# A change to a kernel

A Trainium2 kernel in Tile. Each change is traced through the code before it is run; then its result is given, and at the end why.

## The reference

~~~python
import numpy as np
def setup_inputs():
    batch, seq, hidden, n_heads = (16, 512, 768, 12)
    head_dim = hidden // n_heads
    return {'x': np.random.randn(batch, seq, hidden).astype(np.float32), 'weight': np.random.randn(hidden, hidden).astype(np.float32), 'cos': np.random.randn(seq, head_dim).astype(np.float32), 'sin': np.random.randn(seq, head_dim).astype(np.float32), 'n_heads': n_heads}
def reference(x: np.ndarray, weight: np.ndarray, cos: np.ndarray, sin: np.ndarray, n_heads: int) -> np.ndarray:
    batch, seq, hidden = x.shape
    head_dim = hidden // n_heads
    y = np.matmul(x, weight)
    y = y.reshape(batch, seq, n_heads, head_dim)
    y1, y2 = (y[..., :head_dim // 2].copy(), y[..., head_dim // 2:].copy())
    cos_exp = cos[np.newaxis, :, np.newaxis, :].copy()
    sin_exp = sin[np.newaxis, :, np.newaxis, :].copy()
    cos1, cos2 = (cos_exp[..., :head_dim // 2].copy(), cos_exp[..., head_dim // 2:].copy())
    sin1, sin2 = (sin_exp[..., :head_dim // 2].copy(), sin_exp[..., head_dim // 2:].copy())
    out1 = y1 * cos1 - y2 * sin1
    out2 = y2 * cos2 + y1 * sin2
    out = np.concatenate([out1, out2], axis=-1)
    return out.reshape(batch, seq, hidden).astype(np.float32)
import numpy as _np_drawn
_drawn = setup_inputs
def setup_inputs():
    _np_drawn.random.seed(54217700)
    return _drawn()
~~~

## The kernel

This version passes the check below.

~~~python
from contextlib import ExitStack
import numpy as np
import concourse.bass as bass
import concourse.tile as tile
from concourse import mybir
from concourse.bass import ds, ts
from concourse._compat import with_exitstack
FP32 = mybir.dt.float32
FP16 = mybir.dt.float16
MULT = mybir.AluOpType.mult
ADD = mybir.AluOpType.add
class Flow:
    def __init__(self, nc, tc):
        self.nc, self.tc = nc, tc
        self.eng = {
            "pe": nc.tensor, "dve": nc.vector, "act": nc.scalar,
            "pool": nc.gpsimd, "sp": nc.sync,
        }
        self.sems, self.count, self.known, self.order = {}, {}, {}, {}
        self.wrote, self.readby = {}, {}
        self.seen = {e: {} for e in self.eng}
    def sem(self, name):
        if name not in self.sems:
            self.sems[name] = self.tc.alloc_semaphore("f_" + name)
            self.count[name] = 0
        return self.sems[name]
    def do(self, e, make, reads=(), writes=(), dma=None, tick=True, after=0):
        need = {}
        for k in reads:
            for s, v in self.wrote.get(k, {}).items():
                need[s] = max(need.get(s, 0), v)
        for k in writes:
            for d in (self.wrote, self.readby):
                for s, v in d.get(k, {}).items():
                    need[s] = max(need.get(s, 0), v)
        if e == "pe":
            need.pop("pe", None)
            if after:
                need["pe"] = after
        waits = self.settle(e, need)
        for s, v in waits[:-1]:
            self.eng[e].wait_ge(self.sem(s), v)
        i = make(self.eng[e])
        if waits:
            s, v = waits[-1]
            i.wait_op(self.sem(s), v, "sem-ge")
        name, step = (dma, 16) if dma else (e, 1)
        self.sem(name)
        self.order[name] = len(self.order) + sum(self.count.values())
        at = self.count[name] + step
        if tick or dma:
            i.then_inc(self.sems[name], step)
            self.count[name] = at
            self.known[name, at] = dict(self.seen[e])
        for k in reads:
            d = self.readby.setdefault(k, {})
            d[name] = max(d.get(name, 0), at)
        for k in writes:
            self.wrote[k] = {name: at}
            self.readby[k] = {}
        return i
    def settle(self, e, need):
        seen = self.seen[e]
        left = [(s, v) for s, v in need.items() if seen.get(s, 0) < v]
        out = []
        for s, v in left:
            if any(
                (t, u) != (s, v) and self.known.get((t, u), {}).get(s, 0) >= v
                for t, u in left
            ):
                continue
            out.append((s, v))
        for s, v in left:
            seen[s] = max(seen.get(s, 0), v)
            for t, u in self.known.get((s, v), {}).items():
                seen[t] = max(seen.get(t, 0), u)
        return out
    def finish(self, e, keys):
        need = {}
        for k in keys:
            for d in (self.wrote, self.readby):
                for s, v in d.get(k, {}).items():
                    need[s] = max(need.get(s, 0), v)
        need = {s: v for s, v in need.items() if s not in self.eng}
        old = sorted(self.settle(e, need), key=lambda q: -self.order[q[0]])
        for s, v in old[:1] + old[1::2] + old[2::2][::-1]:
            self.eng[e].wait_ge(self.sem(s), v)
@with_exitstack
def kernel_body(
    ctx: ExitStack,
    tc: tile.TileContext,
    x: bass.AP,
    weight: bass.AP,
    cos: bass.AP,
    sin: bass.AP,
    n_heads: int,
    out: bass.AP,
):
    ctx.enter_context(tc.tile_critical(no_gpsimd_drain=True))
    nc = tc.nc
    f = Flow(nc, tc)
    do = f.do
    P = nc.NUM_PARTITIONS
    B, S, H = x.shape
    NH = int(n_heads)
    D = H // NH
    HD = D // 2
    R = 32
    NQ = P // R
    NT = H // (2 * P)
    SB = S // P
    QB = 4
    NG = B * SB // QB
    NTILE = QB * NG
    CHUNKS = [(t, e) for t in range(NT) for e in range(2)]
    LAST = NG - 1
    BLOCKS = {}
    for g in range(5, 14):
        BLOCKS[g, 1] = "pool" if g % 2 == 0 and g >= 4 else "sp"
    BLOCKS[LAST, 1] = "sp"
    def sbuf(name, shape, dt):
        return nc.alloc_sbuf_tensor(name, shape, dt).ap()
    NX, NB, NBH, NC, NCP, NXT, NXP, NOV = 10, 3, 3, 5, 2, 8, 4, 4
    ident = sbuf("ident", [P, P], FP16)
    cold = sbuf("cold", [P, 512], FP16)
    sin_sb = sbuf("sin_sb", [P, SB, D], FP32)
    csn = sbuf("csn", [P, 2, SB, D], FP32)
    w_raw = sbuf("w_raw", [P, NT, 2, H], FP32)
    w_sb = sbuf("w_sb", [P, NT, 2, H], FP16)
    xs_b = [sbuf(f"xs{i}", [P, H], FP32) for i in range(NX)]
    xb_b = [sbuf(f"xb{i}", [P, 2 * H], FP32) for i in range(NB)]
    xh_b = [sbuf(f"xh{i}", [P, 2 * H], FP16) for i in range(NBH)]
    xc_b = [sbuf(f"xc{i}", [P, H], FP16) for i in range(NC)]
    xd_b = [sbuf(f"xd{i}", [P, 2 * H], FP16) for i in range(NCP)]
    xt_b = [sbuf(f"xt{i}", [P, NT, 2, P], FP16) for i in range(NXT)]
    xp_b = [sbuf(f"xp{i}", [P, 2 * H], FP16) for i in range(NXP)]
    tq_mem = sbuf("tq", [P, 6144], FP32)
    w_flat = w_raw.rearrange("p t e n -> p (t e n)")
    W_HOME = [f"wr{t}{h}" for t, h in CHUNKS]
    def products(at, n, lo, hi):
        mem, base, name = (tq_mem, at, "tq") if at < 6144 else (w_flat, at - 6144, "tw")
        keys = {f"{name}{c // 256}" for j in range(2)
                for c in range(base + j * n + lo, base + j * n + hi, 256)}
        v = mem[:, base : base + 2 * n].rearrange("p (j n) -> p j n", j=2)
        return v[:, :, lo:hi], sorted(keys)
    ident32 = w_flat[:, 3072 : 3072 + P]
    HOMES0, HOMES, HOMESL = (0, 1024, 3072, 4096), (6144, 0, 3072), (0, 1024, 2048, 3072, 4096, 5120)
    ov_b = [sbuf(f"ov{i}", [P, QB * H], FP32) for i in range(NOV)]
    py = nc.alloc_psum_tensor("py", [P, 6 * 512], FP32).ap()
    pt2 = nc.alloc_psum_tensor("pt", [P, 2, 512], FP32).ap()
    pt_b = [pt2[:, i] for i in range(2)]
    HP = P // 2
    def ring(name, n, state={}):
        k = state.get((id(f), name), 0)
        state[id(f), name] = k + 1
        return k % n
    def copy(e, o, i_):
        return lambda eng: (
            eng.copy(out=o, in_=i_) if e == "act" else eng.tensor_copy(out=o, in_=i_)
        )
    def where(i):
        g, s = divmod(i, QB)
        return QB * (g // SB) + s, g % SB
    def pair_of(i):
        return i // QB, (i % QB) // 2
    def is_block(i):
        return pair_of(i) in BLOCKS
    xs, xc, xT = {}, {}, {}
    def load(i, e="sp"):
        b, r = where(i)
        k = ring("xs", NX)
        xs[i] = k
        do(e, lambda eng: eng.dma_start(
            out=xs_b[k], in_=x[b].rearrange("(p r) h -> r p h", r=SB)[r]),
            writes=[f"xs{k}"], dma=f"xs{k}")
    def load_quarter(gh, q):
        g, h = gh
        b, r = where(g * QB + 2 * h)
        e = BLOCKS[gh]
        src = x[b : b + 2].rearrange("b (j a r) (q k) -> r q a (b j) k", r=SB, a=R, q=NQ)
        if q == 0:
            xs[gh] = ring("xh", NBH) if e == "pool" else ring("xb", NB)
        k = xs[gh]
        name = f"xh{k}" if e == "pool" else f"xb{k}"
        buf = xh_b[k] if e == "pool" else xb_b[k]
        dst = buf.rearrange("p (j k) -> p j k", j=2 * NQ)
        do(e, lambda eng: eng.dma_start(out=dst[ts(q, R)], in_=src[r, q]),
           writes=[f"{name}q{q}"], dma=name)
    wv = weight.rearrange("(p t e) n -> t e p n", t=NT, e=2)
    def load_w(c, e="sp"):
        t, h = c
        do(e, lambda eng: eng.dma_start(out=w_raw[:, t, h], in_=wv[t, h]),
           writes=[f"wr{t}{h}"], dma=f"ov{t}_0" if h else f"xb{t}")
    def cast_w(c, e):
        t, h = c
        do(e, copy(e, w_sb[:, t, h], w_raw[:, t, h]),
           reads=[f"wr{t}{h}"], writes=[f"w{t}{h}"])
    def cast(i, e):
        k = xs[i]
        c = ring("xc", NC)
        xc[i] = c
        do(e, copy(e, xc_b[c].rearrange("p (t m e) -> p t m e", t=NT, e=2),
                   xs_b[k].rearrange("p (m t e) -> p t m e", t=NT, e=2)),
           reads=[f"xs{k}"], writes=[f"xc{c}"])
    def turn(i, e):
        c = xc[i]
        k = ring("pt", 2)
        z = ring("xt", NXT)
        src = xc_b[c].rearrange("p (t m e) -> p t e m", t=NT, e=2)
        pt = pt_b[k].bitcast(FP16)[:, 0:H].rearrange("p (t e m) -> p t e m", t=NT, e=2)
        for t, h in CHUNKS:
            do("pe", lambda eng: eng.transpose(pt[:, t, h, :], src[:, t, h, :], ident),
               reads=[f"xc{c}", "ident"], writes=[f"pt{k}"], tick=(t, h) == CHUNKS[-1])
        do(e, copy(e, xt_b[z], pt), reads=[f"pt{k}"], writes=[f"xt{z}"])
        xT[i] = (lambda t, h: xt_b[z][:, t, h, :], f"xt{z}")
    def turn_rows(i, e):
        c = xc[i]
        z = ring("xt", NXT)
        src = xc_b[c].rearrange("p (t m e) -> p t e m", t=NT, e=2)
        pts = [pt_b[r].bitcast(FP16)[:, 0 : H // 2].rearrange(
            "p (t e m) -> p t e m", t=NT, e=2) for r in range(2)]
        for t, h in CHUNKS:
            for r in range(2):
                rows = ts(r, HP)
                do("pe", lambda eng: eng.transpose(
                    pts[r][:, t, h, :], src[rows, t, h, :], ident[rows, rows]),
                    reads=[f"xc{c}", "ident"], writes=[f"pt{r}"], tick=(t, h) == CHUNKS[-1])
        do(e, copy(e, xt_b[z].rearrange("p t e (r m) -> p r (t e) m", r=2),
                   pt2.bitcast(FP16)[:, :, 0 : H // 2].rearrange("p r (c m) -> p r c m", m=HP)),
           reads=["pt0", "pt1"], writes=[f"xt{z}"])
        xT[i] = (lambda t, h: xt_b[z][:, t, h, :], f"xt{z}")
    def cast_pair(gh, e="act"):
        k = xs[gh]
        c = ring("xd", NCP)
        xc[gh] = c
        do(e, copy(e, xd_b[c].rearrange("p (t j e) -> p t j e", t=NT, e=2),
                   xb_b[k].rearrange("p (j t e) -> p t j e", t=NT, e=2)),
           reads=[f"xb{k}q{q}" for q in range(NQ)], writes=[f"xd{c}"])
    def turn_pair(gh):
        g, h = gh
        z = ring("xp", NXP)
        dst = xp_b[z].bitcast(FP32)
        if BLOCKS[gh] == "pool":
            k = xs[gh]
            src = xh_b[k].bitcast(FP32).rearrange("p (j t) -> p t j", t=NT)
            rd = [f"xh{k}q{q}" for q in range(NQ)]
        else:
            c = xc[gh]
            src, rd = xd_b[c].bitcast(FP32), [f"xd{c}"]
        v = xp_b[z].rearrange("p (t m e) -> p t e m", t=NT, e=2)
        do("dve", lambda eng: eng.transpose(out=dst, in_=src), reads=rd, writes=[f"xp{z}"])
        for s in (0, 1):
            xT[g * QB + 2 * h + s] = (
                lambda t, e, s=s: v[:, t, e, ts(s, P)], f"xp{z}")
    def units(g):
        if g < LAST:
            at = [0, 512, 1536, 2048, 3072] if g < LAST - 3 else range(0, 3073, 512)
            if g == LAST - 3:
                at = [0, 512, 1536, 2048, 2560, 3072]
            return [(c, z, py[:, c:z], [f"ps{b}" for b in range(c // 512, z // 512)], "pool")
                    for c, z in zip(at, at[1:])]
        u = [(0, 512, py[:, 0:512], ["ps0"], "pool")]
        for e in ("hold", "pool") * 3 + ("pool", "pe", "pool", "dve", "dve"):
            b, c = len(u) % 8, u[-1][1]
            w = 128 if e == "dve" else 256
            home = pt_b[b - 6] if 6 <= b else py[:, ts(b, 512)]
            u.append((c, c + w, home[:, 0:w], [f"pt{b - 6}" if 6 <= b else f"ps{b}"], e))
        return u
    def pieces(g, s):
        out_, lo = [], s * H
        for c0, c1, ps, banks, _ in units(g):
            step = 512 if len(banks) > 1 else c1 - c0
            for k, b in enumerate(banks):
                a, z = max(lo, c0 + k * step), min(lo + H, c0 + (k + 1) * step)
                if a < z:
                    out_.append((a, z, ps[:, a - c0 : z - c0], b))
        return out_
    def mm_piece(i, piece, c, start, stop, tick):
        g, s = divmod(i, QB)
        a, z, ps, bank = piece
        get, key = xT[i]
        t, h = c
        do("pe", lambda eng: eng.matmul(
            ps, get(t, h), w_sb[:, t, h, a - s * H : z - s * H], start=start, stop=stop),
            reads=[key, f"w{t}{h}"], writes=[bank], tick=tick)
    LAG = 1024
    closed = {}
    def walk(pair, r):
        g, h = divmod(pair, 2)
        for bank in ((0, 1, 2) if r == 0 else (2, 0, 1)):
            opens = (r == 0) == (bank < 2)
            lo = h * 1536 + bank * 512
            parts = [(lo, lo + 512)] if bank != 1 else [(lo, lo + 256), (lo + 256, lo + 512)]
            for a, z in parts:
                i = g * QB + a // H
                for c in CHUNKS:
                    yield z - a, (g, i, a, z, r, c, opens,
                                  opens and (a, c) == (lo, CHUNKS[0]),
                                  c == CHUNKS[-1], z == lo + 512)
    def one(g, i, a, z, r, c, opens, start, ends, whole):
        s, rows, (t, h), bank = i % QB, ts(r, HP), c, a // 512
        get, key = xT[i]
        after = closed[g, bank] if not opens and c == CHUNKS[0] else 0
        do("pe", lambda eng: eng.matmul(
            py[:, a:z], get(t, h)[rows], w_sb[rows, t, h, a - s * H : z - s * H],
            start=start, stop=not opens and ends and whole, skip_group_check=True),
            reads=[key, f"w{t}{h}"], writes=[f"ps{bank}"], tick=ends, after=after)
        if ends and whole and opens:
            closed[g, bank] = f.count["pe"]
        if ends and whole and not opens:
            ready.setdefault(g, set()).add(bank)
    ready, roped = {}, set()
    lines = [[], []]
    at = [0, LAG]
    def both(upto):
        while True:
            n = [(at[r], r) for r in (0, 1) if lines[r]]
            if not n or min(n)[0] >= upto:
                return
            r = min(n)[1]
            cols, what = lines[r].pop(0)
            at[r] += cols
            one(*what)
            g = what[0]
            for u in units(g):
                k = g, u[0]
                if k not in roped and {b for b in range(u[0] // 512, u[1] // 512)} <= ready.get(g, set()):
                    roped.add(k)
                    rope(g, u)
    ov_of = {}
    late, after_all, tq_of, held = [], [], [0], []
    def rope(g, u):
        c0, c1, ps, banks, adder = u
        w, r = c1 - c0, g % SB
        nh = w // D
        whole = 0 < g and (g, c0 // 1536) < (LAST - 4, 1)
        if adder == "dve":
            home = xs_b[0][:, 0:512].rearrange("p (j n) -> p j n", j=2)
            tq, keys = home[:, :, c0 % 256 : c0 % 256 + w], ["xs0"]
        elif 0 < g < LAST:
            lo = c0 % 1536
            if lo == 0:
                tq_of[0] = HOMES[ring("tq", len(HOMES))]
            tq, keys = products(tq_of[0], 1536, lo, lo + w)
            if tq_of[0] >= 6144:
                keys = keys + W_HOME
        elif held:
            tq, keys = products(held[0], 512, 256, 512)
        else:
            homes = HOMESL if g else HOMES0
            home = homes[ring(f"tq{g}", len(homes))]
            if adder == "hold":
                held.append(home)
            tq, keys = products(home, 512, 0, 256) if adder == "hold" else products(home, w, 0, w)
        do("dve", lambda eng: eng.tensor_tensor(
            out=tq.rearrange("p j (h d) -> p j h d", d=D),
            in0=ps.rearrange("p (h d) -> p h d", d=D)
            .unsqueeze(1).broadcast_to((P, 2, nh, D)),
            in1=csn[:, :, r, :].unsqueeze(2).broadcast_to((P, 2, nh, D)),
            op=MULT), reads=banks + ["csn"], writes=keys)
        if g not in ov_of:
            ov_of[g] = ring("ov", NOV)
        o = ov_of[g]
        if whole:
            if c0 % 1536 == 0:
                return
            c0, w = c0 - 512, 1536
            tq, keys = products(tq_of[0], 1536, 0, 1536)
        if adder == "hold":
            return
        if adder == "dve":
            if c0 % 256 == 0:
                return
            c0, w, tq = c0 - 128, 256, home
        if held:
            c0, w = c0 - 256, 512
            tq, keys = products(held.pop(), 512, 0, 512)
        def add():
            do(adder, lambda eng: eng.tensor_tensor(
                out=ov_b[o][:, ds(c0, w)].rearrange("p (h t d) -> p h t d", t=2, d=HD),
                in0=tq[:, 0].rearrange("p (h t d) -> p h t d", t=2, d=HD),
                in1=tq[:, 1].rearrange("p (h t d) -> p h t d", t=2, d=HD)[:, :, ::-1, :],
                op=ADD), reads=[q for q in keys if q not in W_HOME], writes=[f"ov{o}c{c}" for c in range(c0, c1, 64)])
        def add_pe():
            halves = tq[:, 0], tq[:, 1].rearrange("p (h t d) -> p h t d", t=2, d=HD)[:, :, ::-1, :]
            ps = py[:, 2048 : 2048 + w]
            for j in range(2):
                do("pe", lambda eng: eng.matmul(ps, ident32, halves[j], start=j == 0, stop=j == 1),
                   reads=keys + ["ident32"], writes=["ps4"], tick=j == 1)
            do("act", copy("act", ov_b[o][:, ds(c0, w)], ps), reads=["ps4"],
               writes=[f"ov{o}c{c}" for c in range(c0, c1, 64)])
        if adder == "pe":
            after_all.append(add_pe)
        elif adder == "dve":
            late.append(add)
        else:
            add()
    def store(g, c0, c1, e):
        o = ov_of[g]
        b, r = where(g * QB)
        s0, s1 = c0 // H, -(-c1 // H)
        dst = out.rearrange("b (p r) h -> r p b h", r=SB)[r, :, b + s0 : b + s1]
        src = ov_b[o].rearrange("p (b h) -> p b h", b=QB)[:, s0:s1]
        if (c1 - c0) % H:
            dst = dst[:, 0, c0 - s0 * H : c1 - s0 * H]
            src = src[:, 0, c0 - s0 * H : c1 - s0 * H]
        do(e, lambda eng: eng.dma_start(out=dst, in_=src),
           reads=[f"ov{o}c{c}" for c in range(c0, c1, 64)],
           dma=f"xs{c0 // 256 % NX}" if (c1 - c0) % H else f"ov{o}_{c0}")
    do("dve", lambda eng: eng.memset(cold, 0.0), writes=["cold"])
    do("pool", lambda eng: eng.memset(ident, 0.0), writes=["ident"])
    do("pool", lambda eng: eng.affine_select(
        out=ident, in_=ident, compare_op=mybir.AluOpType.not_equal, fill=1.0,
        base=0, pattern=[[-1, P]], channel_multiplier=1), writes=["ident"])
    order = [0, 1, "w0", 2, "w1", "w2", 3, "w3", "w4", "w5"]
    for k in order:
        if isinstance(k, int):
            load(k)
        else:
            load_w(CHUNKS[int(k[1])])
    do("sp", lambda eng: eng.dma_start(
        out=csn[:, 0], in_=cos.rearrange("(p r) d -> p r d", r=SB)), writes=["cos"], dma="ov3_0")
    do("sp", lambda eng: eng.dma_start(
        out=sin_sb, in_=sin.rearrange("(p r) d -> p r d", r=SB)), writes=["sin"], dma="ov3_1536")
    fetch, quarters = [], []
    soon = [p for p in sorted(BLOCKS) if BLOCKS[p] == "sp"]
    for i in range(QB, NTILE):
        if soon and i >= max(2, soon[0][0] - 1) * QB:
            quarters += [(soon[0], q) for q in (0, 2, 1, 3)]
            soon.pop(0)
        if not is_block(i):
            fetch.append(i)
            for _ in range(2 if i == QB * (LAST - 1) else 1):
                if quarters:
                    fetch.append(quarters.pop(0))
        elif quarters and quarters[0][0] == pair_of(i):
            fetch.append(quarters.pop(0))
    fetched = [0]
    xs_used, xb_used = [0], [0]
    xs_sent, xb_sent = [4], [0]
    def pump():
        while fetched[0] < len(fetch):
            j = fetch[fetched[0]]
            if isinstance(j, int):
                if xs_sent[0] - xs_used[0] >= NX:
                    return
                load(j)
                xs_sent[0] += 1
            else:
                if j[1] == 0:
                    if xb_sent[0] - xb_used[0] >= NB:
                        return
                    xb_sent[0] += 1
                load_quarter(*j)
            fetched[0] += 1
    WARM = 12
    warmed = [0]
    def warm(k):
        for _ in range(k):
            b = warmed[0] % 6
            do("pe", lambda eng: eng.matmul(
                py[:, ts(b, 512)], cold[:, 0:P], cold, start=True, stop=warmed[0] < WARM - 6),
                reads=["cold"], writes=[f"ps{b}"], tick=False)
            warmed[0] += 1
    def mm0(i, c):
        last = c == CHUNKS[-1]
        ps = pieces(0, i)
        for p in ps:
            a, z, _, bank = p
            stop = last and (z % 512 == 0)
            mm_piece(i, p, c, False, stop, tick=last or p is ps[-1])
    def castx(i, e):
        cast(i, e)
        xs_used[0] += 1
    U0 = units(0)
    warm(9)
    castx(0, "act")
    turn(0, "dve")
    castx(1, "act")
    warm(3)
    turn(1, "dve")
    castx(2, "act")
    cast_w(CHUNKS[0], "dve")
    for i in (0, 1):
        mm0(i, CHUNKS[0])
    turn(2, "act")
    castx(3, "act")
    for c in CHUNKS[1:3]:
        cast_w(c, "dve")
        for i in (0, 1):
            mm0(i, c)
    for c in CHUNKS[:2]:
        mm0(2, c)
    turn(3, "act")
    mm0(2, CHUNKS[2])
    for c in CHUNKS[3:5]:
        cast_w(c, "dve")
        for i in (0, 1, 2):
            mm0(i, c)
    cast_w(CHUNKS[5], "dve")
    do("dve", lambda eng: eng.tensor_copy(
        out=csn[:, 1, :, 0:HD], in_=sin_sb[:, :, HD:D]), reads=["sin"], writes=["csn1"])
    do("dve", lambda eng: eng.tensor_scalar_mul(
        out=csn[:, 1, :, HD:D], in0=sin_sb[:, :, 0:HD], scalar1=-1.0),
        reads=["sin", "csn1", "cos"], writes=["csn"])
    assert not quarters
    pump()
    rows_on = [False]
    state = {"cast": 4, "turn": 4, "bturn": 0, "pool": 0}
    pairs = sorted(BLOCKS)
    pool_pairs = [p for p in pairs if BLOCKS[p] == "pool"]
    def casts(upto, most=NTILE):
        while state["cast"] < min(upto, NTILE) and most > 0:
            most -= 1
            i = state["cast"]
            state["cast"] += 1
            if not is_block(i):
                castx(i, "act")
            elif i % 2 == 0 and BLOCKS[pair_of(i)] == "sp" and pair_of(i) not in xc:
                cast_pair(pair_of(i))
                xb_used[0] += 1
            pump()
    def turns(upto, most=NTILE):
        while state["turn"] < min(upto, NTILE) and most > 0:
            i = state["turn"]
            state["turn"] += 1
            if not is_block(i):
                most -= 1
                (turn_rows if rows_on[0] else turn)(i, "act")
    def bturns(upto):
        while state["bturn"] < len(pairs):
            gh = pairs[state["bturn"]]
            if gh[0] * QB + 2 * gh[1] >= upto:
                return
            turn_pair(gh)
            state["bturn"] += 1
    def pool_loads(upto):
        while state["pool"] < len(pool_pairs):
            gh = pool_pairs[state["pool"]]
            if gh[0] * QB + 2 * gh[1] >= upto:
                return
            for q in (0, 2, 1, 3):
                load_quarter(gh, q)
            state["pool"] += 1
    stores = {}
    for g in range(LAST):
        for h in (0, 2):
            i = QB * (g + 1) + h
            q = (g, h * H, (h + 2) * H, "act")
            if g < 3:
                i += g + 1
            elif g < LAST - 4:
                i += QB + (1 if g in (3, LAST - 5) else 2)
            elif g < LAST - 2:
                i = QB * (LAST - 2) + 2 * (g - LAST + 4) + h // 2
            else:
                q = q[:3] + ("sp",)
            stores.setdefault(i, []).append(q)
    C_AHEAD, T_AHEAD, B_AHEAD, P_AHEAD = 5, 3, 4, 20
    ROWS = QB * LAST - 2
    for i in (0, 1):
        mm0(i, CHUNKS[5])
    rope(0, U0[0])
    rope(0, U0[1])
    mm0(2, CHUNKS[5])
    rope(0, U0[2])
    casts(6)
    for c in CHUNKS[:3]:
        mm0(3, c)
    turns(5)
    for c in CHUNKS[3:5]:
        mm0(3, c)
    turns(6)
    mm0(3, CHUNKS[5])
    rope(0, U0[3])
    casts(8)
    for i in range(QB, NTILE):
        g, s = divmod(i, QB)
        us = units(g)
        done_to = (s + 1) * H
        rows_on[0] = QB <= i <= QB * LAST
        if i == QB * (LAST - 2) + 2:
            cast_pair((LAST, 1))
            xb_used[0] += 1
        if i < ROWS:
            if s % 2 == 0:
                for r in range(2):
                    lines[r].extend(walk(i // 2, r))
            for n in range(1, 4):
                both((i - QB) * 4608 + n * 1536)
                if n == (1 if i > QB else 2):
                    turns(i + T_AHEAD, 1)
        if i == ROWS:
            both(NTILE * 4608)
        for n, p in enumerate(pieces(g, s)) if i >= ROWS else ():
            a, z, _, bank = p
            if n == 1 and i < QB * LAST:
                turns(i + T_AHEAD, 1)
            for c in CHUNKS:
                mm_piece(i, p, c, c == CHUNKS[0], c == CHUNKS[-1],
                         tick=c == CHUNKS[-1])
            for u in us:
                if u[1] == z:
                    rope(g, u)
        bturns(i + (B_AHEAD if i < QB * (LAST - 2) else 9))
        if i == 2 * QB:
            do("pool", lambda eng: eng.tensor_copy(out=ident32, in_=ident),
               reads=["ident"], writes=["ident32", "wr20"])
        turns(i + 1 + (T_AHEAD if i > QB else 2), 1)
        casts(i + 1 + (C_AHEAD if i > QB else 4), 1 + i % 2)
        pool_loads(i + P_AHEAD)
        for q in stores.get(i, ()):
            store(*q)
        if g == LAST:
            if s == 2:
                store(g, 0, H, "sp")
            if s == 3:
                store(g, H, 2 * H, "act")
    nc.gpsimd.drain()
    store(LAST, 2 * H, 2048, "sp")
    store(LAST, 2048, 3 * H, "sp")
    for add in after_all + late:
        add()
    store(LAST, 3 * H, 3 * H + 256, "act")
    store(LAST, 3 * H + 256, 3 * H + 512, "sp")
    store(LAST, 3 * H + 512, 4 * H, "sp")
    f.finish("act", [f"ov{o}c{c}" for o in range(NOV) for c in range(0, QB * H, 64)])
_INS = ['x', 'weight', 'cos', 'sin', 'n_heads']
_OUTS = [((16, 512, 768), 'float32')]
_NUMBERS = {'n_heads': 12}
def kernel(**inputs):
    import numpy as _np
    import concourse.bacc as _bacc
    import concourse.tile as _tile
    from concourse import mybir as _mybir
    from concourse.bass_utils import run_bass_kernel_spmd as _run
    nc = _bacc.Bacc("TRN2", target_bir_lowering=False, num_devices=1)
    arrays, args = {}, []
    for name in _INS:
        if name in _NUMBERS:
            args.append(_NUMBERS[name])
            continue
        a = _np.ascontiguousarray(inputs[name])
        if a.dtype.kind in "iu":
            a = a.astype(_np.int64)
        arrays[f"in_{name}_dram"] = a
        args.append(nc.dram_tensor(f"in_{name}_dram", a.shape, _mybir.dt.from_np(a.dtype), kind="ExternalInput").ap())
    for i, (shape, dtype) in enumerate(_OUTS):
        dt = _mybir.dt.from_np(_np.dtype(dtype))
        args.append(nc.dram_tensor(f"out_{i}_dram", shape, dt, kind="ExternalOutput").ap())
    with _tile.TileContext(nc) as tc:
        kernel_body(tc, *args)
    r = _run(nc, [arrays], core_ids=[0])
    got = tuple(r.results[0][f"out_{i}_dram"] for i in range(len(_OUTS)))
    return got[0]
~~~

## The check

Each version is built for the chip and then run in the instruction-level simulator with its race detector on. The run must end, and the outputs must be finite and agree with the reference within bounds. A version can fail by a data race, a semaphore race, a deadlock, NaN or inf, wrong values, a read of memory that it has not written, or a refusal by the build. The simulator fills memory that was never written with NaN and refuses most reads of bytes that still belong to an earlier tile. Tile gives a tile its slot at its first write; tiles of one tag take their slots in the order in which the code first writes them, while other ready work may be reordered; a deadlock over slots is found when the kernel is built.

## Change 1, to the kernel above

~~~diff
--- before.py
+++ after.py
@@ -109,6 +109,7 @@
     NQ = P // R
     NT = H // (2 * P)
     SB = S // P
+    NEW = B - SB
     QB = 4
     NG = B * SB // QB
     NTILE = QB * NG
@@ -120,17 +121,17 @@
     BLOCKS[LAST, 1] = "sp"
     def sbuf(name, shape, dt):
         return nc.alloc_sbuf_tensor(name, shape, dt).ap()
-    NX, NB, NBH, NC, NCP, NXT, NXP, NOV = 10, 3, 3, 5, 2, 8, 4, 4
+    NX, NB, NBH, NC, NCP, NXT, NXP, NOV = 6, 3, 3, 3, 2, 8, 4, 4
     ident = sbuf("ident", [P, P], FP16)
     cold = sbuf("cold", [P, 512], FP16)
-    sin_sb = sbuf("sin_sb", [P, SB, D], FP32)
-    csn = sbuf("csn", [P, 2, SB, D], FP32)
+    sin_sb = sbuf("sin_sb", [P, 2, 2, D], FP32)
+    csn = sbuf("csn", [P, 2, 2, 4, D], FP32)
     w_raw = sbuf("w_raw", [P, NT, 2, H], FP32)
     w_sb = sbuf("w_sb", [P, NT, 2, H], FP16)
-    xs_b = [sbuf(f"xs{i}", [P, H], FP32) for i in range(NX)]
+    xs_b = [sbuf(f"xs{i}", [P, 2 * H], FP32) for i in range(NX)]
     xb_b = [sbuf(f"xb{i}", [P, 2 * H], FP32) for i in range(NB)]
     xh_b = [sbuf(f"xh{i}", [P, 2 * H], FP16) for i in range(NBH)]
-    xc_b = [sbuf(f"xc{i}", [P, H], FP16) for i in range(NC)]
+    xc_b = [sbuf(f"xc{i}", [P, 2 * H], FP16) for i in range(NC)]
     xd_b = [sbuf(f"xd{i}", [P, 2 * H], FP16) for i in range(NCP)]
     xt_b = [sbuf(f"xt{i}", [P, NT, 2, P], FP16) for i in range(NXT)]
     xp_b = [sbuf(f"xp{i}", [P, 2 * H], FP16) for i in range(NXP)]
@@ -160,32 +161,51 @@
         )
     def where(i):
         g, s = divmod(i, QB)
-        return QB * (g // SB) + s, g % SB
+        return (g, s) if g < NEW else (NEW + s, g - NEW)
     def pair_of(i):
         return i // QB, (i % QB) // 2
     def is_block(i):
         return pair_of(i) in BLOCKS
     xs, xc, xT = {}, {}, {}
+    def by_tile(pr):
+        return pr < 6 or pr >= 2 * NEW
     def load(i, e="sp"):
         b, r = where(i)
-        k = ring("xs", NX)
-        xs[i] = k
+        pr, h = divmod(i, 2)
+        if h == 0:
+            xs[pr] = ring("xs", NX)
+        k = xs[pr]
         do(e, lambda eng: eng.dma_start(
-            out=xs_b[k], in_=x[b].rearrange("(p r) h -> r p h", r=SB)[r]),
-            writes=[f"xs{k}"], dma=f"xs{k}")
+            out=xs_b[k][:, ts(h, H)],
+            in_=x[b].rearrange("(u p v) h -> u v p h", p=P, v=2)[r // 2, r % 2]),
+            writes=[f"xs{k}_{h}"], dma=f"xs{k}_{h}")
+    def load_two(pr, e="sp"):
+        b, r = where(2 * pr)
+        k = xs[pr] = ring("xs", NX)
+        do(e, lambda eng: eng.dma_start(
+            out=xs_b[k], in_=x[b].rearrange("(u p v) h -> u p (v h)", p=P, v=2)[r // 2]),
+            writes=[f"xs{k}_0", f"xs{k}_1"], dma=f"xs{k}_0")
     def load_quarter(gh, q):
         g, h = gh
         b, r = where(g * QB + 2 * h)
         e = BLOCKS[gh]
-        src = x[b : b + 2].rearrange("b (j a r) (q k) -> r q a (b j) k", r=SB, a=R, q=NQ)
         if q == 0:
             xs[gh] = ring("xh", NBH) if e == "pool" else ring("xb", NB)
         k = xs[gh]
         name = f"xh{k}" if e == "pool" else f"xb{k}"
         buf = xh_b[k] if e == "pool" else xb_b[k]
-        dst = buf.rearrange("p (j k) -> p j k", j=2 * NQ)
-        do(e, lambda eng: eng.dma_start(out=dst[ts(q, R)], in_=src[r, q]),
-           writes=[f"{name}q{q}"], dma=name)
+        dst = buf.rearrange("p (j s k) -> p s j k", j=NQ, s=2)[ts(q, R)]
+        if g < NEW:
+            src = x[b].rearrange("(u a w) (q k) -> u q a w k", u=2, a=R, q=NQ)[r // 2, q]
+            do(e, lambda eng: eng.dma_start(
+                out=buf.rearrange("p (w k) -> p w k", w=2 * NQ)[ts(q, R)], in_=src),
+               writes=[f"{name}q{q}"], dma=name)
+            return
+        for s in range(2):
+            src = x[b + s].rearrange(
+                "(u a j v) (q k) -> u v q a j k", u=2, a=R, v=2, q=NQ)[r // 2, r % 2, q]
+            do(e, lambda eng: eng.dma_start(out=dst[:, s], in_=src),
+               writes=[f"{name}q{q}" if s else f"{name}q{q}s"], dma=name)
     wv = weight.rearrange("(p t e) n -> t e p n", t=NT, e=2)
     def load_w(c, e="sp"):
         t, h = c
@@ -196,27 +216,37 @@
         do(e, copy(e, w_sb[:, t, h], w_raw[:, t, h]),
            reads=[f"wr{t}{h}"], writes=[f"w{t}{h}"])
     def cast(i, e):
-        k = xs[i]
-        c = ring("xc", NC)
-        xc[i] = c
+        pr, h = divmod(i, 2)
+        k = xs[pr]
+        if h == 0:
+            xc[pr] = ring("xc", NC)
+        c = xc[pr]
+        do(e, copy(e, xc_b[c].rearrange("p (t m e) -> p t m e", t=NT, e=2)[:, :, ts(h, P)],
+                   xs_b[k][:, ts(h, H)].rearrange("p (m t e) -> p t m e", t=NT, e=2)),
+           reads=[f"xs{k}_{h}"], writes=[f"xc{c}_{h}"])
+    def cast_two(pr, e):
+        k = xs[pr]
+        c = xc[pr] = ring("xc", NC)
         do(e, copy(e, xc_b[c].rearrange("p (t m e) -> p t m e", t=NT, e=2),
                    xs_b[k].rearrange("p (m t e) -> p t m e", t=NT, e=2)),
-           reads=[f"xs{k}"], writes=[f"xc{c}"])
+           reads=[f"xs{k}_0", f"xs{k}_1"], writes=[f"xc{c}_0", f"xc{c}_1"])
+    def turned_from(i):
+        c, h = xc[i // 2], i % 2
+        return (xc_b[c].rearrange("p (t m e) -> p t e m", t=NT, e=2)[:, :, :, ts(h, P)],
+                f"xc{c}_{h}")
     def turn(i, e):
-        c = xc[i]
+        src, from_ = turned_from(i)
         k = ring("pt", 2)
         z = ring("xt", NXT)
-        src = xc_b[c].rearrange("p (t m e) -> p t e m", t=NT, e=2)
         pt = pt_b[k].bitcast(FP16)[:, 0:H].rearrange("p (t e m) -> p t e m", t=NT, e=2)
         for t, h in CHUNKS:
             do("pe", lambda eng: eng.transpose(pt[:, t, h, :], src[:, t, h, :], ident),
-               reads=[f"xc{c}", "ident"], writes=[f"pt{k}"], tick=(t, h) == CHUNKS[-1])
+               reads=[from_, "ident"], writes=[f"pt{k}"], tick=(t, h) == CHUNKS[-1])
         do(e, copy(e, xt_b[z], pt), reads=[f"pt{k}"], writes=[f"xt{z}"])
         xT[i] = (lambda t, h: xt_b[z][:, t, h, :], f"xt{z}")
     def turn_rows(i, e):
-        c = xc[i]
+        src, from_ = turned_from(i)
         z = ring("xt", NXT)
-        src = xc_b[c].rearrange("p (t m e) -> p t e m", t=NT, e=2)
         pts = [pt_b[r].bitcast(FP16)[:, 0 : H // 2].rearrange(
             "p (t e m) -> p t e m", t=NT, e=2) for r in range(2)]
         for t, h in CHUNKS:
@@ -224,7 +254,7 @@
                 rows = ts(r, HP)
                 do("pe", lambda eng: eng.transpose(
                     pts[r][:, t, h, :], src[rows, t, h, :], ident[rows, rows]),
-                    reads=[f"xc{c}", "ident"], writes=[f"pt{r}"], tick=(t, h) == CHUNKS[-1])
+                    reads=[from_, "ident"], writes=[f"pt{r}"], tick=(t, h) == CHUNKS[-1])
         do(e, copy(e, xt_b[z].rearrange("p t e (r m) -> p r (t e) m", r=2),
                    pt2.bitcast(FP16)[:, :, 0 : H // 2].rearrange("p r (c m) -> p r c m", m=HP)),
            reads=["pt0", "pt1"], writes=[f"xt{z}"])
@@ -235,7 +265,7 @@
         xc[gh] = c
         do(e, copy(e, xd_b[c].rearrange("p (t j e) -> p t j e", t=NT, e=2),
                    xb_b[k].rearrange("p (j t e) -> p t j e", t=NT, e=2)),
-           reads=[f"xb{k}q{q}" for q in range(NQ)], writes=[f"xd{c}"])
+           reads=[f"xb{k}q{q}{o}" for q in range(NQ) for o in ("", "s")], writes=[f"xd{c}"])
     def turn_pair(gh):
         g, h = gh
         z = ring("xp", NXP)
@@ -243,15 +273,15 @@
         if BLOCKS[gh] == "pool":
             k = xs[gh]
             src = xh_b[k].bitcast(FP32).rearrange("p (j t) -> p t j", t=NT)
-            rd = [f"xh{k}q{q}" for q in range(NQ)]
+            rd = [f"xh{k}q{q}{o}" for q in range(NQ) for o in ("", "s")]
         else:
             c = xc[gh]
             src, rd = xd_b[c].bitcast(FP32), [f"xd{c}"]
-        v = xp_b[z].rearrange("p (t m e) -> p t e m", t=NT, e=2)
+        v = xp_b[z].rearrange("p (t j s a e) -> p t e s a j", t=NT, j=NQ, s=2, e=2)
         do("dve", lambda eng: eng.transpose(out=dst, in_=src), reads=rd, writes=[f"xp{z}"])
         for s in (0, 1):
             xT[g * QB + 2 * h + s] = (
-                lambda t, e, s=s: v[:, t, e, ts(s, P)], f"xp{z}")
+                lambda t, e, s=s: v[:, t, e, s], f"xp{z}")
     def units(g):
         if g < LAST:
             at = [0, 512, 1536, 2048, 3072] if g < LAST - 3 else range(0, 3073, 512)
@@ -331,8 +361,13 @@
     late, after_all, tq_of, held = [], [], [0], []
     def rope(g, u):
         c0, c1, ps, banks, adder = u
-        w, r = c1 - c0, g % SB
+        w = c1 - c0
         nh = w // D
+        if g >= NEW:
+            u, v = divmod(g - NEW, 2)
+        else:
+            u, v = c0 // 1536, 0
+        mixed = g < NEW and w > 512
         whole = 0 < g and (g, c0 // 1536) < (LAST - 4, 1)
         if adder == "dve":
             home = xs_b[0][:, 0:512].rearrange("p (j n) -> p j n", j=2)
@@ -352,12 +387,18 @@
             if adder == "hold":
                 held.append(home)
             tq, keys = products(home, 512, 0, 256) if adder == "hold" else products(home, w, 0, w)
-        do("dve", lambda eng: eng.tensor_tensor(
-            out=tq.rearrange("p j (h d) -> p j h d", d=D),
-            in0=ps.rearrange("p (h d) -> p h d", d=D)
-            .unsqueeze(1).broadcast_to((P, 2, nh, D)),
-            in1=csn[:, :, r, :].unsqueeze(2).broadcast_to((P, 2, nh, D)),
-            op=MULT), reads=banks + ["csn"], writes=keys)
+        if mixed:
+            make = lambda eng: eng.tensor_tensor(
+                out=tq, in0=ps.unsqueeze(1).broadcast_to((P, 2, w)),
+                in1=csn[:, u].rearrange("p j g d -> p (j g) d")
+                .unsqueeze(2).broadcast_to((P, 8, w // 256, D)), op=MULT)
+        else:
+            make = lambda eng: eng.tensor_tensor(
+                out=tq.rearrange("p j (h d) -> p j h d", d=D),
+                in0=ps.rearrange("p (h d) -> p h d", d=D)
+                .unsqueeze(1).broadcast_to((P, 2, nh, D)),
+                in1=csn[:, u, :, v, :].unsqueeze(2).broadcast_to((P, 2, nh, D)), op=MULT)
+        do("dve", make, reads=banks + ["csnx" if mixed else "csn"], writes=keys)
         if g not in ov_of:
             ov_of[g] = ring("ov", NOV)
         o = ov_of[g]
@@ -397,16 +438,21 @@
             add()
     def store(g, c0, c1, e):
         o = ov_of[g]
-        b, r = where(g * QB)
+        if g < NEW:
+            dst = out[g].rearrange("(u p v) h -> u p (v h)", p=P, v=2)[c0 // (2 * H)]
+            do(e, lambda eng: eng.dma_start(out=dst, in_=ov_b[o][:, c0:c1]),
+               reads=[f"ov{o}c{c}" for c in range(c0, c1, 64)], dma=f"ov{o}_{c0}")
+            return
         s0, s1 = c0 // H, -(-c1 // H)
-        dst = out.rearrange("b (p r) h -> r p b h", r=SB)[r, :, b + s0 : b + s1]
+        u, v = divmod(g - NEW, 2)
+        dst = out.rearrange("b (u p v) h -> u v p b h", p=P, v=2)[u, v, :, NEW + s0 : NEW + s1]
         src = ov_b[o].rearrange("p (b h) -> p b h", b=QB)[:, s0:s1]
         if (c1 - c0) % H:
             dst = dst[:, 0, c0 - s0 * H : c1 - s0 * H]
             src = src[:, 0, c0 - s0 * H : c1 - s0 * H]
         do(e, lambda eng: eng.dma_start(out=dst, in_=src),
            reads=[f"ov{o}c{c}" for c in range(c0, c1, 64)],
-           dma=f"xs{c0 // 256 % NX}" if (c1 - c0) % H else f"ov{o}_{c0}")
+           dma=f"xs{c0 // 256 % NX}_0" if (c1 - c0) % H else f"ov{o}_{c0}")
     do("dve", lambda eng: eng.memset(cold, 0.0), writes=["cold"])
     do("pool", lambda eng: eng.memset(ident, 0.0), writes=["ident"])
     do("pool", lambda eng: eng.affine_select(
@@ -419,33 +465,45 @@
         else:
             load_w(CHUNKS[int(k[1])])
     do("sp", lambda eng: eng.dma_start(
-        out=csn[:, 0], in_=cos.rearrange("(p r) d -> p r d", r=SB)), writes=["cos"], dma="ov3_0")
+        out=csn[:, :, 0, 0:2].rearrange("p u v d -> p u (v d)"),
+        in_=cos.rearrange("(u p v) d -> p u (v d)", p=P, v=2)), writes=["cos"], dma="ov3_0")
     do("sp", lambda eng: eng.dma_start(
-        out=sin_sb, in_=sin.rearrange("(p r) d -> p r d", r=SB)), writes=["sin"], dma="ov3_1536")
+        out=sin_sb.rearrange("p u v d -> p u (v d)"),
+        in_=sin.rearrange("(u p v) d -> p u (v d)", p=P, v=2)), writes=["sin"], dma="ov3_1536")
     fetch, quarters = [], []
     soon = [p for p in sorted(BLOCKS) if BLOCKS[p] == "sp"]
-    for i in range(QB, NTILE):
-        if soon and i >= max(2, soon[0][0] - 1) * QB:
+    for pr in range(2, NTILE // 2):
+        if soon and 2 * pr >= max(2, soon[0][0] - 1) * QB:
             quarters += [(soon[0], q) for q in (0, 2, 1, 3)]
             soon.pop(0)
-        if not is_block(i):
-            fetch.append(i)
-            for _ in range(2 if i == QB * (LAST - 1) else 1):
+        for i in (2 * pr, 2 * pr + 1):
+            if is_block(i):
+                if quarters and quarters[0][0] == pair_of(i):
+                    fetch.append(quarters.pop(0))
+                continue
+            if by_tile(pr):
+                fetch.append(i)
+            elif i % 2 == 0:
+                fetch.append(("two", pr))
+                continue
+            for _ in range(2 if not by_tile(pr) or i == QB * (LAST - 1) else 1):
                 if quarters:
                     fetch.append(quarters.pop(0))
-        elif quarters and quarters[0][0] == pair_of(i):
-            fetch.append(quarters.pop(0))
     fetched = [0]
     xs_used, xb_used = [0], [0]
-    xs_sent, xb_sent = [4], [0]
+    xs_sent, xb_sent = [2], [0]
     def pump():
         while fetched[0] < len(fetch):
             j = fetch[fetched[0]]
-            if isinstance(j, int):
-                if xs_sent[0] - xs_used[0] >= NX:
-                    return
-                load(j)
-                xs_sent[0] += 1
+            if isinstance(j, int) or j[0] == "two":
+                if isinstance(j, tuple) or j % 2 == 0:
+                    if xs_sent[0] - xs_used[0] >= NX:
+                        return
+                    xs_sent[0] += 1
+                if isinstance(j, tuple):
+                    load_two(j[1])
+                else:
+                    load(j)
             else:
                 if j[1] == 0:
                     if xb_sent[0] - xb_used[0] >= NB:
@@ -470,8 +528,11 @@
             stop = last and (z % 512 == 0)
             mm_piece(i, p, c, False, stop, tick=last or p is ps[-1])
     def castx(i, e):
-        cast(i, e)
-        xs_used[0] += 1
+        if by_tile(i // 2):
+            cast(i, e)
+        elif i % 2:
+            cast_two(i // 2, e)
+        xs_used[0] += i % 2
     U0 = units(0)
     warm(9)
     castx(0, "act")
@@ -499,10 +560,14 @@
             mm0(i, c)
     cast_w(CHUNKS[5], "dve")
     do("dve", lambda eng: eng.tensor_copy(
-        out=csn[:, 1, :, 0:HD], in_=sin_sb[:, :, HD:D]), reads=["sin"], writes=["csn1"])
+        out=csn[:, :, 1, 0:2, 0:HD], in_=sin_sb[:, :, :, HD:D]), reads=["sin"], writes=["csn1"])
     do("dve", lambda eng: eng.tensor_scalar_mul(
-        out=csn[:, 1, :, HD:D], in0=sin_sb[:, :, 0:HD], scalar1=-1.0),
+        out=csn[:, :, 1, 0:2, HD:D], in0=sin_sb[:, :, :, 0:HD], scalar1=-1.0),
         reads=["sin", "csn1", "cos"], writes=["csn"])
+    two = csn.rearrange("p u j g d -> p (u j) g d")
+    do("pool", lambda eng: eng.tensor_copy(
+        out=two[:, :, 2:4], in_=two[:, :, 1:2].broadcast_to((P, 4, 2, D))),
+        reads=["csn"], writes=["csnx"])
     assert not quarters
     pump()
     rows_on = [False]
~~~

### Trace

1. Hunks in order.
- `NEW = 12`.
- NX 10→6, NC 5→3; `xs_b` and `xc_b` become pairs; `csn` becomes [P,2,2,4,D], `sin_sb` [P,2,2,D].
- `where`: g<12 gives batch g, r=s; otherwise batch 12+s, r=g−12. Row = 256u+2p+v.
- `load`, `load_two`: keys and semaphores `xs{k}_{h}`.
- `load_quarter`: one DMA for g<12; otherwise two, keys `q{q}s` and `q{q}`, one semaphore.
- `cast`, `cast_two`, `turned_from`: keys `xc{c}_{h}`.
- `cast_pair` and `turn_pair` also read the `s` keys; `v` gets a new layout `t e s a j`.
- `rope`: a `mixed` multiply reading `csnx`. The key `"xs0"` is unchanged.
- `store`: new DRAM views, semaphore `xs{..}_0`.
- cos/sin loads, `fetch`, `pump`, `castx`, and a Pool copy into `csn` groups 2:4.

2. Space per partition, in bytes. ident 256, cold 1024, sin 1024, csn 4096, w_raw 18432, w_sb 9216, xs 36864, xb 18432, xh 9216, xc 9216, xd 6144, xt 12288, xp 12288, tq 24576, ov 49152. Total 212224. The Trainium skill, "SBUF — State Buffer", gives about 208 KiB usable, 212992. It fits by a few hundred bytes.

3. Mixed multiply. Within 1536 columns, 0..767 are v=0 and 768..1535 are v=1. A unit with w>512 is 512..1536, w=1024: four 256-column groups needing v=0,1,1,1. Groups 0:2 hold v=0,1 and the Pool copy puts `two[:, :, 1:2]` into 2:4, which matches. `in1` is (P,8,4,64), 2048 elements in order j, g, head, d; `out` is (P,2,1024) in the same order. Units with w=512 at c0=0 or 1536 use v=0, correct. With g≥12, g=12 has 512-wide units 2048.., and `mixed` is false. For g=11, `at` is the five-point list, so 2048..3072 is mixed with u=1. Whether the builder accepts operands of differing shape and equal count is not shown in the printed lines.

4. `csnx`. Pool reads `csn` after the DVE `tensor_scalar_mul`, which itself read `cos` and `csn1`. Mixed ropes wait on `csnx`; plain ropes read only groups 0:2, which Pool does not write. The previous Pool instruction writes `ident`, unrelated bytes.

5. Block layout, g<12. Row within the half is 8a+w with w=2j+s; tile partition p=4a+j gives row 2p+s. Buffer is (j s k), k=192. `cast_pair` regroups to (t, j s m, e) with m=32. The 32×32 DVE transpose of FP32 words swaps a and m in each block, giving partition 32q+m and free order (t j s a e). Hidden index 192q+6m+2t+e equals (32q+m)·6+2t+e, matching `wv`. The view `[t,e,s]` yields (a, j), column 4a+j = p. For g≥12, `(u a j v)` gives 256u+8a+2j+v, the same p. The stationary operand now has two free dimensions; acceptance is not shown by the printed lines.

6. Quarter DMAs for g≥12: pairs (12,1) pool, (13,1) sp, (15,1) sp. Can a write of `q0s` overrun an older reader? Writing key `q0s` collects `readby`, and `cast_pair` and `turn_pair` register reads of the `s` keys on every use, so the wait exists. In the reverse direction, `load_w` shares semaphores `xb{t}`, as early loads long since waited on. Readers wait on all eight keys, so on the full count of eight DMAs. Does a writer wait on a partial count? A write resets nothing until issued, so `wrote[q0]` from the previous use is a partial value, but `settle` drops it when the reader in `readby` already knows the full count. For `q0s` first written at g≥12, `wrote` is empty and only the reader is waited. No partial wait arises.

7. Ring `xs`. Slots go per non-block pair in order. Pairs 0..9 take ten; g=5..13 take one each (pairs 10,12,…,26), nine; pairs 28, 29, 30 take three. Total 22, indices 0..21. Index 18 is pair 26, slot 0; pairs 28, 29, 30 get slots 1, 2, 3. `xs_sent` starts at 2, `xs_used` rises at odd tiles after the cast is traced, so the reader is on record before a reload. `load_two` writes both keys, waiting on both readers. `xs[pr]` uses integer keys and `xs[gh]` tuples, no clash.

8. Ring `xc`, three pair slots. At the end of trip i casts reach i+6, turns i+4. The cast of a non-block pair reuses the slot of the third non-block pair before it, at least six tiles earlier, already turned. With `cast_two` at the odd tile: is a tile turned before its cast is traced? Casts advance 1+i%2 per trip: state 8 before the loop, 9 after i=4 (cap 9), 11 after i=5, 12 after i=6, 14 capped to 13 after i=7; so i+6 afterwards. Tile 12 is cast when state passes 13, at i=8 (state 14). Turns: at end of i=8, `turns(12,1)` covers tiles up to 11; tile 12 is turned at the end of i=9. The cast comes first.

9. The `"dve"` adder writes `xs_b[0][:, 0:512]` under key `"xs0"`, a name nothing else now uses. Before, that key ordered the write after the last load and cast of slot 0. The last users of these bytes are now the loads of pair 26 (by tile, since 26≥24): tile 52's DMA under `xs0_0` and its ACT cast. Does another chain order them? The multiply reads `banks`, written by matmuls of tile 63 in g=15. PE earlier transposed tile 52 after waiting on that ACT cast, which waited on the DMA. The Trainium skill, "PSUM — Partial Sum Buffer", says matmuls start and complete in program order, and the DVE waits on a later PE tick. So load → cast → PE → DVE is a complete chain, and no later load targets slot 0. The two writes and the add stay ordered among themselves by `"xs0"`.

10. Store semaphores. Partial stores at c0=1536, 2048, 2304, 2560, 2816 give c0//256 = 6, 8, 9, 10, 11, mod 6 = 0, 2, 3, 4, 5. `store(LAST, 2*H, 2048)` has width 512, `2048..2304` 256, the last three 256. Five distinct semaphores. Is each increment ordered after earlier waits on that semaphore? `xs3_0` was last waited by the ACT cast of tile 60; the store is on ACT after its adds. `xs0_0`, `xs2_0`, `xs4_0`, `xs5_0` are issued on SP after waits on adds of g=15, which follow PE work that follows those casts. Each carries a single outstanding DMA.

11. Fetch. By-tile pairs add one quarter per tile, except tile 56, which adds two; "two" pairs add two after the odd tile. For sp block (7,1), quarters queue at pr=12 (24≥24): two there, none at block pair 13 (mismatch), two at pr=14, before pair 15. (5,1) queues at pr=8 and drains over pairs 8 and 9. (13,1) queues at pr=24, by tile: two, then two at pr=26. (15,1) queues at pr=28: 2+1+1 by tile 58. `assert not quarters` holds. `cast_pair((15,1))` runs at i=54 and needs `xs[(15,1)]` and all quarters traced. At the end of i=53 casts reach 59, so tile 58 was loaded; the last quarter follows tile 58 in `fetch`, ungated, within the same `pump`. With six pair slots it is well ahead.

12. Stores for g<12 map columns (v h) of half u to rows 256u+2p+v; g≥12 uses u,v from g−12 and batch 12+s, as `where` does. The cos view uses the same row split.

13. Weighing. No certain fault is found. The riskiest access is the write to `xs_b[0]` under the stale key `"xs0"`, closed by `reads=banks + [...]` on g=15 matmuls, with slot 0 last loaded for pair 26. Remaining risk lies in builder acceptance of the mixed shapes, the two-dimensional stationary operand and the margin of a few hundred bytes. The forecast is a pass.

Verdict before the run: it passes the check (chance of passing: 66 in 100).

### Result

The version was refused by the build.

~~~text
AssertionError: matmul: the stationary operand (lhsT) lowers to [[1536, 64], [2, 32], [128, 4]], which must be a [K, M] pattern with exactly one free dimension (got 3 dims including the partition dim); slice or rearrange lhsT so its free dims merge (the compiler back end: "RHS AP can only have one free dimension")
  line 353, in both: one(*what)
  line 334, in one: do("pe", lambda eng: eng.matmul(
  line 43, in do: i = make(self.eng[e])
  line 334, in <lambda>: do("pe", lambda eng: eng.matmul(
~~~

## Trying a fix

The matmul in `one` received a stationary operand with 64 partitions (step 1536) and two free dimensions, `[2, 32]` and `[128, 4]`; one is allowed. The view `v` in `turn_pair` sets them: in `t j s a e`, a steps 2 elements and j steps 128, so (a, j) cannot merge. Reversing them fails too, since s separates them: 32 * 2 = 64, not 128. The change's `(j s k)` buffer and 8a+2j+v rows set this off. Step 5 derived both dimensions but left acceptance open. The repair must place 128 columns of one tile at one constant step, while column p still holds row 256u+2p+v. Layout `(s j k)` with rows 64j+2a+v does so through p = 32j+a. Both load branches share the slip; the two-DMA form covers both with three-dimensional patterns.

~~~diff
--- before.py
+++ after.py
@@ -195,14 +195,9 @@
         name = f"xh{k}" if e == "pool" else f"xb{k}"
         buf = xh_b[k] if e == "pool" else xb_b[k]
-        dst = buf.rearrange("p (j s k) -> p s j k", j=NQ, s=2)[ts(q, R)]
-        if g < NEW:
-            src = x[b].rearrange("(u a w) (q k) -> u q a w k", u=2, a=R, q=NQ)[r // 2, q]
-            do(e, lambda eng: eng.dma_start(
-                out=buf.rearrange("p (w k) -> p w k", w=2 * NQ)[ts(q, R)], in_=src),
-               writes=[f"{name}q{q}"], dma=name)
-            return
+        dst = buf.rearrange("p (s j k) -> p s j k", j=NQ, s=2)[ts(q, R)]
         for s in range(2):
-            src = x[b + s].rearrange(
-                "(u a j v) (q k) -> u v q a j k", u=2, a=R, v=2, q=NQ)[r // 2, r % 2, q]
+            b, r = where(g * QB + 2 * h + s)
+            src = x[b].rearrange(
+                "(u j a v) (q k) -> u v q a j k", u=2, a=R, v=2, q=NQ)[r // 2, r % 2, q]
             do(e, lambda eng: eng.dma_start(out=dst[:, s], in_=src),
                writes=[f"{name}q{q}" if s else f"{name}q{q}s"], dma=name)
@@ -278,9 +273,9 @@
             c = xc[gh]
             src, rd = xd_b[c].bitcast(FP32), [f"xd{c}"]
-        v = xp_b[z].rearrange("p (t j s a e) -> p t e s a j", t=NT, j=NQ, s=2, e=2)
+        v = xp_b[z].rearrange("p (t m e) -> p t e m", t=NT, e=2)
         do("dve", lambda eng: eng.transpose(out=dst, in_=src), reads=rd, writes=[f"xp{z}"])
         for s in (0, 1):
             xT[g * QB + 2 * h + s] = (
-                lambda t, e, s=s: v[:, t, e, s], f"xp{z}")
+                lambda t, e, s=s: v[:, t, e, ts(s, P)], f"xp{z}")
     def units(g):
         if g < LAST:
~~~

Each block operand becomes one free dimension of 128 elements at step 2, and `where` selects v for g below 12 and the batch for g from 12 on. Space is unchanged. Each block now takes eight DMAs on its semaphore; readers already name all eight keys, so they wait for the full count. The `mixed` multiply was built before the refusal. What remains is a race or wrong value hidden in the later groups and last stores. Chance of passing: 77 in 100.

The patched version passed the check.

The run confirms that the build accepts the one-dimension operand and that the outputs agree; the patched version was not run on a chip. The patch cures the fault and keeps the paired rows. It gives up the single DMA per quarter for g below 12: four DMAs for such a block become eight. The layout change and the split were tested only together. The destination of the transpose in `turn_pair` may be another place to restore the order.

## Why change 1 failed

The deciding rule comes from the message: the stationary operand of a matmul must have exactly one free dimension. Before the change, a block's view was `"p (t m e) -> p t e m"` cut by `ts(s, P)`. The columns of one tile lay next to each other in `m`, so the cut stayed a single dimension, and taking 64 rows of it changed only the partitions.

On a chip. The build refuses this version, so no program exists and nothing reaches a chip.

The trace in hindsight. Step 5 reached the spot and left it: "The stationary operand now has two free dimensions; acceptance is not shown by the printed lines." Step 13 listed it as a remaining risk, yet forecast a pass, which assumed acceptance. The steps and counts could be read from the printed `rearrange`, and every stationary operand of the passing kernel had one free dimension.

The stale key `"xs0"` and the mixed shapes remain in the patched version, which passes.

To carry over. When a change alters the view passed as the stationary operand of a matmul without `perf_mode=DoubleRow`, write out each free dim's step and count; unless they merge into one dim (outer step = inner step × inner count), the build refuses it.
